# A change to a kernel

A Trainium2 kernel in Tile. Each change is traced through the code before it is run; then its result is given, and at the end why.

## The inputs

From the reference program:

~~~python
D_MODEL = 1024
BATCH = 1
SEQ = 1024
DEPTH = 1
HEAD_DIM = 64
NSA_HEADS = 8
NSA_KV = 2
NSA_REP = NSA_HEADS // NSA_KV
RWKV_HEADS = 8
NSA_WIDTH = NSA_HEADS * HEAD_DIM
RWKV_WIDTH = RWKV_HEADS * HEAD_DIM
MIX_WIDTH = NSA_WIDTH + RWKV_WIDTH
KV_WIDTH = NSA_KV * HEAD_DIM
ROPE_DIM = HEAD_DIM // 4
ROPE_THETA = 500000.0
CMP_BLOCK = 32
CMP_STRIDE = 16
CMP_HIDDEN = 256
SEL_BLOCK = 64
SEL_TOPK = 8
WINDOW = 512
Q_BLOCK = 128
DECAY_RANK = 64
ICLR_RANK = 64
RWKV_SHIFT_WIDTH = 3 * RWKV_WIDTH + DECAY_RANK + ICLR_RANK
IN_SIZES = (NSA_WIDTH, KV_WIDTH, KV_WIDTH, KV_WIDTH, KV_WIDTH, KV_WIDTH, KV_WIDTH,
            3 * NSA_HEADS, NSA_WIDTH, RWKV_SHIFT_WIDTH, RWKV_WIDTH)
IN_WIDTH = sum(IN_SIZES)
SCALE = HEAD_DIM ** -0.5
RMS_EPS = 1e-6
GN_EPS = 64e-5
NEG_INF = -1e30
FORCE_BONUS = 1e3
kernel_name = "hymba_nsa_rwkv7_hybrid"
_drawn_inputs = setup_inputs
def setup_inputs(seed: int = 0) -> dict:
    key = jax.random.key(seed)
    ks = jax.random.split(key, 24)
    f32 = jnp.float32
    def nrm(k, shape, scale):
        return jax.random.normal(k, shape, f32) * scale
    L = DEPTH
    return {
        "x": nrm(ks[0], (BATCH, SEQ, D_MODEL), 1.0),
        "norm_g": 1.0 + nrm(ks[1], (L, D_MODEL), 0.05),
        "w_in": nrm(ks[2], (L, D_MODEL, IN_WIDTH), D_MODEL ** -0.5),
        "cmp_pos_k": nrm(ks[3], (L, CMP_BLOCK, HEAD_DIM), 0.1),
        "cmp_w1_k": nrm(ks[4], (L, CMP_BLOCK * HEAD_DIM, CMP_HIDDEN), (CMP_BLOCK * HEAD_DIM) ** -0.5),
        "cmp_w2_k": nrm(ks[5], (L, CMP_HIDDEN, HEAD_DIM), CMP_HIDDEN ** -0.5),
        "cmp_pos_v": nrm(ks[6], (L, CMP_BLOCK, HEAD_DIM), 0.1),
        "cmp_w1_v": nrm(ks[7], (L, CMP_BLOCK * HEAD_DIM, CMP_HIDDEN), (CMP_BLOCK * HEAD_DIM) ** -0.5),
        "cmp_w2_v": nrm(ks[8], (L, CMP_HIDDEN, HEAD_DIM), CMP_HIDDEN ** -0.5),
        "shift_mu": jax.random.uniform(ks[9], (L, RWKV_SHIFT_WIDTH), f32),
        "decay_w0": jax.random.uniform(ks[10], (L, RWKV_WIDTH), f32, -4.0, 1.0),
        "decay_up": nrm(ks[11], (L, DECAY_RANK, RWKV_WIDTH), 0.1 * DECAY_RANK ** -0.5),
        "iclr_a0": nrm(ks[12], (L, RWKV_WIDTH), 0.5),
        "iclr_up": nrm(ks[13], (L, ICLR_RANK, RWKV_WIDTH), 0.5 * ICLR_RANK ** -0.5),
        "k_k": 0.85 + nrm(ks[14], (L, RWKV_WIDTH), 0.05),
        "k_a": 1.0 + nrm(ks[15], (L, RWKV_WIDTH), 0.05),
        "r_k": nrm(ks[16], (L, RWKV_WIDTH), 0.1),
        "gn_w": 1.0 + nrm(ks[17], (L, RWKV_WIDTH), 0.05),
        "gn_b": nrm(ks[18], (L, RWKV_WIDTH), 0.02),
        "w_out": nrm(ks[19], (L, MIX_WIDTH, D_MODEL), MIX_WIDTH ** -0.5),
        "final_g": 1.0 + nrm(ks[20], (D_MODEL,), 0.05),
    }
def setup_inputs(seed=0):
    import zlib
    import numpy as np
    out = dict(_drawn_inputs(seed))
    spreads = {}
    factors = {'cmp_pos_k': 8.0,
     'cmp_w1_k': 3.713,
     'cmp_w2_k': 3.753,
     'cmp_pos_v': 6.011,
     'decay_up': 8.0,
     'k_k': 6.378,
     'k_a': 2.952,
     'gn_w': 3.099,
     'gn_b': 7.681}
    for name, (base, spread) in spreads.items():
        noise = np.random.default_rng([zlib.crc32(name.encode()), seed]).standard_normal(out[name].shape)
        drawn = base * np.exp(spread * noise) if base else spread * noise
        out[name] = __import__('jax').numpy.asarray(drawn.astype(out[name].dtype))
    for name, factor in factors.items():
        out[name] = (out[name] * factor).astype(out[name].dtype)
    return out
~~~

## The kernel

This version passes the check below. Parts that the changes do not touch are left out, as marked.

~~~python
import math
from contextlib import ExitStack
import numpy as np
import concourse.bass as bass
import concourse.tile as tile
from concourse import mybir
from concourse.masks import make_identity
FT = mybir.dt.float32
FR = mybir.dt.float32r
BF = mybir.dt.bfloat16
I32 = mybir.dt.int32
AF = mybir.ActivationFunctionType
OP = mybir.AluOpType
# ... lines 14 to 16 left out
S = 1024
D = 1024
# ... lines 19 to 23 left out
def shape_constants():
# ... lines 25 to 28 left out
    inv = f32(500000.0) ** (-np.arange(half, dtype=f32) / f32(half))
# ... lines 30 to 63 left out
def trunk_kernel(ctx, tc, x, norm_g, w_in, cmp_pos_k, cmp_w1_k, cmp_w2_k, cmp_pos_v, cmp_w1_v,
# ... lines 65 to 67 left out
    V, A, G, T = nc.vector, nc.scalar, nc.gpsimd, nc.tensor
    def plain(a):
        return a.bitcast(FT) if a.dtype == FR else a
    def dma(o, i):
        return nc.sync.dma_start(plain(o), plain(i))
# ... lines 73 to 75 left out
    def pool(stack, name, side=None, space=None, bufs=1):
        kw = dict(name=name, bufs=bufs, reuse_waits="tile")
# ... lines 78 to 81 left out
        return stack.enter_context(tc.tile_pool(**kw))
    const = ctx.enter_context(tc.tile_pool(name="const", bufs=1, side="left"))
    small = ctx.enter_context(tc.tile_pool(name="small", bufs=2, side="left"))
    dram = ctx.enter_context(tc.tile_pool(name="dram", bufs=1, space=DRAM))
    proj_stack, start_stack, rwkv_stack, elem_stack = (ExitStack() for _ in range(4))
    pj = pool(proj_stack, "pj", "left")
# ... lines 88 to 90 left out
    def st(dt=FT, name="st"):
        return pj.tile([128, 512], dt, tag="st", name=name, bufs=3)
    def mm(o, l, r, start=True, stop=True):
        return T.matmul(o, l, r, start=start, stop=stop)
# ... lines 95 to 155 left out
        V.tensor_scalar(ii, v.bitcast(I32), 1, None, op0=OP.arith_shift_right)
# ... lines 157 to 173 left out
    dQ = dram.tile([512, S], FT, name="dQ")
    dU = dram.tile([128, 3, 512], FR, name="dU")
    dG = dram.tile([2, 40, S], FR, name="dG")
    dQH = dram.tile([512, S], FR, name="dQH")
    dQL = dram.tile([512, S], FR, name="dQL")
    dKH = [dram.tile([128, S], FR, name=f"dKH{b}") for b in range(2)]
    dKL = [dram.tile([128, S], FR, name=f"dKL{b}") for b in range(2)]
    dKC = [dram.tile([128, S], FT, name=f"dKC{b}") for b in range(2)]
    dKF = [dram.tile([128, S], FT, name=f"dKF{b}") for b in range(2)]
# ... lines 183 to 190 left out
    wv = w_in.rearrange("l (k p) c -> p (l k) c", p=128)
    gt = const.tile([128, 8, 24], FT, name="gt")
    def start_stage():
        sp = pool(start_stack, "start", "right")
# ... lines 195 to 201 left out
        wh, wl = [], []
        raws = []
        for q in range(4):
            dma(xts[q + 1], xr[q + 1])
            raw = sp.tile([128, 2, 280], FT, name=f"vr{q}")
# ... lines 207 to 215 left out
        for raw in raws:
# ... lines 217 to 223 left out
        for t in range(8):
            xt = xts[t]
# ... lines 226 to 241 left out
            pv = p.rearrange("p (k t) -> p k t", t=128)
            A.activation(hh[half][:, :, o], pv, AF.Copy)
            V.tensor_tensor(hl[half][:, :, o], pv, hh[half][:, :, o].bitcast(FT), op=OP.subtract)
        for t in range(8):
            half, o = t // 4, slice((t % 4) * 128, (t % 4) * 128 + 128)
            if t == 5:
                prepare_constants(prow)
                G.tensor_copy(pair01, pair)
            p = psJ("pv")
            for k in range(8):
                a, b = hh[half][:, k, o], hl[half][:, k, o]
                mm(p[:, :280], a, wh[k], start=(k == 0), stop=False)
                mm(p[:, :280], b, wh[k], start=False, stop=False)
                mm(p[:, :280], a, wl[k], start=False, stop=(k == 7))
            vs_ = st()
            A.activation(vs_[:, 0:256], p[:, 0:256], AF.Copy)
# ... lines 258 to 260 left out
        V.tensor_scalar(gt, gt, 0.5, 0.5, op0=OP.mult, op1=OP.add)
        up = sp.tile([128, 3, 512], FR, name="up")
        for i in range(2):
            A.activation(up[:, i, :], ups[i], AF.Copy)
            r = slice(i * 64, i * 64 + 64)
            G.tensor_tensor(up[r, 2, :], ups[i][r], up[r, i, :].bitcast(FT), op=OP.subtract)
        dma(dU, up)
        ar_ = sp.tile([40, 2, S], FT, name="augr")
        dma(ar_, aug.rearrange("b p t -> p b t"))
# ... lines 270 to 320 stand in the diff
        def through(self, name):
            last = [g.name for g in self.groups].index(name)
            while self.at < last or (self.at == last and self.gen is not None):
                self.step(1)
    def shifted(i, outs):
        last = []
        def use(p, half):
            mt = pj.tile([128, 513], FT, tag="mt", name="mt", bufs=1)
            if half == 0:
                G.memset(mt[:, 0:1], 0.0)
            else:
                G.tensor_copy(mt[:, 0:1], last[0])
            A.activation(mt[:, 1:513], p, AF.Copy, scale=mu(i))
            if half == 0:
                last.append(small.tile([128, 1], FT, tag="last", name="last"))
                G.tensor_copy(last[0], mt[:, 512:513])
            V.scalar_tensor_tensor(outs[half], p, omm(i), mt[:, 0:512], op0=OP.mult, op1=OP.add)
        return use
    wS = pj.tile([128, S], FR, name="wS")
    aS = pj.tile([128, S], FR, name="aS")
    up_f = {}
    state = [None]
    HP = [slice(0, 64), slice(64, 128)]
    OP_ = [slice(64, 128), slice(0, 64)]
    def r2(name, bufs, shape=(128, 512), dt=FT):
        return rw.tile(list(shape), dt, tag=name, name=name, bufs=bufs)
    def e2(name, bufs, shape=(128, 512)):
        return re.tile(list(shape), FT, tag=name, name=name, bufs=bufs)
    def s2t():
        return e2("s2", 5)
    def psb1(tag, bufs=1):
        return lambda name: rps.tile([128, 512], FT, tag=tag, name=name, bufs=bufs)
    psE, psB, psN, psC, psY = psb1("E"), psb1("B", 2), psb1("N"), psb1("C"), psb1("Y")
    def v3(t, n=64):
        return t.rearrange("p (c t) -> p c t", t=n)
    FI = (slice(0, 256), slice(256, 512))
    def wkv_load(n):
        fp, qd = n // 4, n % 4
        ts_ = slice(qd * 256, qd * 256 + 256)
        rkv = [e2("mix" + "rkv"[i], 2) for i in range(3)]
        for i in range(3):
            dma(rkv[i].rearrange("p (f t) -> p f t", f=2),
                dM[i].rearrange("f p t -> p f t")[:, 2 * fp:2 * fp + 2, ts_])
        if qd == 0:
            up_f[fp] = rw.tile([128, 3, 256], FR, tag="up", name="up", bufs=1)
            dma(up_f[fp], dU[:, :, fp * 256:fp * 256 + 256])
        U[n] = dict(rkv=rkv)
    def wkv_elementwise(n):
        fp, qd = n // 4, n % 4
        r, k, v = U[n]["rkv"]
        hs = slice(qd * 256, qd * 256 + 256)
        up = up_f[fp]
        sq = s2t()
        for fi in range(2):
            A.activation(sq[:, FI[fi]], k[:, FI[fi]], AF.Square, scale=kkc(2 * fp + fi))
        p = psE("pss")
        for c in range(4):
# ... lines 378 to 383 stand in the diff
        p = psE("pw")
        for fi in range(2):
            fs = slice(fi * 128, fi * 128 + 128)
            mm(p[:, FI[fi]], up[:, 0, fs], wS[:, hs], stop=False)
            mm(p[:, FI[fi]], up[0:64, 2, fs], wS[0:64, hs], start=False)
        cum = s2t()
        for fi in range(2):
# ... lines 391 to 401 stand in the diff
            mm(p[:, FI[fi]], up[:, 1, fs], aS[:, hs], stop=False)
            mm(p[:, FI[fi]], up[64:128, 2, fs], aS[64:128, hs], start=False)
        th = s2t()
        for fi in range(2):
            A.activation(th[:, FI[fi]], p[:, FI[fi]], AF.Tanh, bias=ha0(2 * fp + fi), scale=0.5)
        yield
        pn = psE("pn")
        for c in range(4):
            T.transpose(pn[:, c * 128:(c + 1) * 128], rn[:, c * 128:(c + 1) * 128], ident)
        kkn = s2t()
        for fi in range(2):
            V.scalar_tensor_tensor(kkn[:, FI[fi]], k[:, FI[fi]], kkc(2 * fp + fi), pn[:, FI[fi]],
# ... lines 414 to 438 stand in the diff
        U[n].update(ar=ar, bk=bk, PC=PC, v=v, dg=dg)
        yield
        p = psE("pbon")
        mm(p, ones2, rk)
        sv = s2t()
        V.tensor_tensor(sv, p, v, op=OP.mult)
        dma(dS[n], sv)
        yield
    def wkv_products(n):
        u = U[n]
        ar, bk, v = u["ar"], u["bk"], u["v"]
        g = [r2(f"g{e}", 3, (128, 8, 2, 64)) for e in range(2)]
        cr = r2("cr", 1, (128, 8, 32))
        dA = dram.tile([2, 2, 8, 32, 32], FT, tag="dA", name="dA", bufs=2)
        dT = dram.tile([2, 2, 8, 32, 32], FT, tag="dT", name="dT", bufs=2)
        for q in range(2):
            p = [psB("pp"), psB("pp")]
            for c in range(4):
                for e in range(2):
                    l = bk[HP[e], q * 4 + c, e:e + 2, :].rearrange("p a t -> p (a t)")
                    mm(p[e][:, c * 128:(c + 1) * 128], l, ar[HP[e], q * 4 + c, :, :])
            for e in range(2):
                V.tensor_tensor(g[e][:, q * 4:q * 4 + 4].rearrange("p c a t -> p c (a t)"),
                                p[e].rearrange("p (c t) -> p c t", t=128),
                                pair01.unsqueeze(1).to_broadcast([128, 4, 128]), op=OP.mult)
            yield
        b2 = bk[:, :, 0:2, :].rearrange("p c a t -> p c (a t)")
        V.tensor_tensor(b2, b2, u["PC"].unsqueeze(2).to_broadcast([128, 8, 128]), op=OP.mult)
        b3 = bk[64:128, :, 2, :]
        G.tensor_tensor(b3, b3, u["PC"][64:128].unsqueeze(2).to_broadcast([64, 8, 64]), op=OP.mult)
        for e in range(2):
# ... lines 470 to 473 left out
            dma(g[e][HP[e], :, 0, :], ar[HP[e], :, 0, :])
        la = r2("la", 1, (128, 32, 32))
        for q in range(4):
            dma(la[q * 32:(q + 1) * 32], dA.rearrange("e b c s t -> (e b c) s t"))
        lt = r2("lt", 1, (128, 8, 32))
        dma(lt.rearrange("p a b -> p (a b)"), misc[:, M_LANE:M_END])
        tmp = r2("ltmp", 1, (128, 80))
        tt = r2("tt", 2, (128, 8, 64))
        yield
        for e in range(2):
            G.memset(tt[e * 64 + 32:e * 64 + 64, :, 0:32], 0.0)
        for j in range(31):
            m, n = j // 4 + 1, 31 - j
            tv = tmp[:, :m * n].rearrange("p (m n) -> p m n", n=n)
            G.tensor_tensor(tv, la[:, j:j + 1, j + 1:].to_broadcast([128, m, n]),
                            lt[:, :m, j:j + 1].to_broadcast([128, m, n]), op=OP.mult)
            G.tensor_tensor(lt[:, :m, j + 1:], lt[:, :m, j + 1:], tv, op=OP.add)
# ... lines 491 to 497 left out
                    dT[e, b].rearrange("c s t -> s c t"))
        u.update(g=g, tt=tt, cr=cr)
        yield
    def wkv_values(n):
        u = U[n]
# ... lines 503 to 508 stand in the diff
                T.transpose(p[e][:, c * 64:(c + 1) * 64],
                            bk[HP[e], c, e:e + 2, :].rearrange("p a t -> p (a t)"), ident[HP[e], HP[e]])
        for e in range(2):
            A.activation(bt[e].rearrange("p a b -> p (a b)"), p[e], AF.Copy)
        yield
        p = psB("pvt")
        for c in range(8):
            for e in range(2):
                mm(p[OP_[e], c * 64:(c + 1) * 64], v[HP[e], c * 64:(c + 1) * 64], center[HP[e], HP[e]])
        for e in range(2):
            A.activation(x1[e][OP_[e]].rearrange("p a b -> p (a b)"), p[OP_[e]], AF.Copy)
        u.update(x1=x1, bt=bt)
        yield
    def wkv_inverse(n):
        u = U[n]
        tt, cr = u["tt"], u["cr"]
        t11 = r2("t11", 1, (128, 8, 32))
        for e in range(2):
            rows = slice(e * 64, e * 64 + 32)
            V.transpose(t11[rows], tt[rows, :, 0:32])
        yield
        p = psN("px")
        for c in range(8):
            for e in range(2):
                rows, orow = slice(e * 64, e * 64 + 32), slice(e * 64 + 32, e * 64 + 64)
                mm(p[orow, c * 32:(c + 1) * 32], cr[rows, c, :], t11[rows, c, :])
        xs = t11
        for e in range(2):
            orow = slice(e * 64 + 32, e * 64 + 64)
            A.activation(xs[orow].rearrange("p a b -> p (a b)"), p[orow, :256], AF.Copy)
        yield
        p = psN("pt12")
        for c in range(8):
            for e in range(2):
                rows, orow = slice(e * 64, e * 64 + 32), slice(e * 64 + 32, e * 64 + 64)
                mm(p[rows, c * 32:(c + 1) * 32], xs[orow, c, :], tt[orow, c, 32:64])
        for e in range(2):
            rows = slice(e * 64, e * 64 + 32)
            V.tensor_copy(tt[rows, :, 32:64], p[rows, :256].rearrange("p (c t) -> p c t", t=32))
        yield
    def wkv_chain(n):
# ... lines 550 to 558 stand in the diff
            pc = psC("pc")
            pv = pc[:, 0:384].rearrange("p (f w) -> p f w", w=192)
            z = small.tile([128, 2, 64], FT, tag="z", name="z", bufs=1)
# ... lines 562 to 568 stand in the diff
                   stop=False)
            yield
            for fi, e in pairs:
                mm(pv[HP[e], fi, 64:128], tt[HP[e], sl[fi], :], z[HP[e], fi, :])
            to, at_ = (x1, c + 1) if c < 3 else (U[n + 1]["x1"], 0) if qd < 3 else (None, 0)
            if to:
# ... lines 575 to 589 stand in the diff
                   stop=(fi == 1))
            if c == 3:
                sq, y = r2("nq", 1), r2("ny", 1)
                A.activation(sq, py, AF.Square)
                for fi in range(2):
                    A.activation(y[:, FI[fi]], py[:, FI[fi]], AF.Copy, scale=gnw(2 * fp + fi))
                u.update(sq=sq, y=y)
            yield
    def wkv_norm(n):
        u = U[n]
        fp, qd, sq, y = n // 4, n % 4, u["sq"], u["y"]
        p = psN("pvar")
        for c in range(4):
# ... lines 603 to 608 stand in the diff
        pn = psN("pyn")
        for c in range(4):
            T.transpose(pn[:, c * 128:(c + 1) * 128], rs[:, c * 128:(c + 1) * 128], ident)
        sv = r2("nq", 1)
        dma(sv, dS[n])
        V.tensor_tensor(y, y, pn, op=OP.mult)
        for fi in range(2):
            V.scalar_tensor_tensor(y[:, FI[fi]], y[:, FI[fi]], gnb(2 * fp + fi), sv[:, FI[fi]],
                                   op0=OP.add, op1=OP.add)
        dma(dY.rearrange("f p t -> p f t")[:, 2 * fp:2 * fp + 2, qd * 256:qd * 256 + 256],
            y.rearrange("p (f t) -> p f t", f=2))
        yield
    def silu2(dst):
        def use(p, half):
            o = st(name="silu")
            A.activation(o, p, AF.Tanh, scale=0.5)
            V.scalar_tensor_tensor(o, o, 1.0, p, op0=OP.add, op1=OP.mult)
            dma(dst[:, half * 512:half * 512 + 512], o)
        return use
    def split_out(scale, dfull, dh, dl, rows0):
        def use(p, half):
            hs = slice(half * 512, half * 512 + 512)
            a, ah, al = st(FT, "spa"), st(FR, "sph"), st(FR, "spl")
            A.activation(a, p, AF.Copy, scale=scale)
            A.activation(ah, a, AF.Copy)
            V.tensor_tensor(al, a, ah.bitcast(FT), op=OP.subtract)
            dma(dfull[rows0:rows0 + 128, hs], a)
            for e in range(2):
                r = slice(e * 64 + 16, e * 64 + 64)
# ... lines 638 to 641 left out
    def rotate(n, srcs, dhs, dls):
        rows = 16 * n
        ct, sn = c4([128, S], FT, "ropc"), c4([128, S], FT, "rops")
        for i, tb in enumerate((ct, sn)):
            dma(tb[:rows], rope[i:i + 1].to_broadcast([n, 16, S]))
        a, w = c4([128, S], FT, "ropa"), c4([128, S], FT, "ropw")
        per = n // len(srcs)
        for i, sr in enumerate(srcs):
            v = sr.rearrange("(h d) t -> h d t", d=64)
            dma(a[i * per * 16:(i + 1) * per * 16], v[:, 0:16, :])
            for h in range(per):
                o = (i * per + h) * 16
                dma(w[o:o + 8], v[h, 8:16, :])
                dma(w[o + 8:o + 16], v[h, 0:8, :])
        yield
        G.tensor_tensor(a[:rows], a[:rows], ct[:rows], op=OP.mult)
        G.tensor_tensor(w[:rows], w[:rows], sn[:rows], op=OP.mult)
        yield
        G.tensor_tensor(a[:rows], a[:rows], w[:rows], op=OP.add)
        h_, l_ = c4([128, S], FR, "roph"), c4([128, S], FR, "ropl")
        G.tensor_copy(h_[:rows], a[:rows])
        yield
        G.tensor_tensor(l_[:rows], a[:rows], h_[:rows].bitcast(FT), op=OP.subtract)
        for i in range(len(srcs)):
            for d, t in ((dhs[i], h_), (dls[i], l_)):
                dma(d.rearrange("(h d) t -> h d t", d=64)[:, 0:16, :],
                    t[i * per * 16:(i + 1) * per * 16])
        yield
    def compress(b, w1, w2):
        kc = []
        for g in range(2):
            k2 = c4([128, S], FT, "kc2")
            dma(k2[0:64, :], dKC[b][g * 64:g * 64 + 64, :])
            dma(k2[64:128, 0:1023], dKC[b][g * 64:g * 64 + 64, 1:1024])
            kc.append(k2.rearrange("p (b s) -> p s b", s=16))
        w1v = w1.rearrange("l (u p) c -> p (l u) c", p=128)
        w2t = cp.tile([128, 2, 64], FT, tag="w2", name="w2", bufs=1)
        dma(w2t, w2.rearrange("l (n p) d -> p (l n) d", p=128))
        s2 = cp.tile([128, 2, 126], FT, tag="cs2", name="cs2", bufs=1)
        def load(q):
            wt = c4([128, 4, 256], FT, "w1")
            dma(wt, w1v[:, q * 4:q * 4 + 4, :])
            return wt
        def pick(q):
# ... lines 686 to 702 stand in the diff
            wt = ready.pop(0)
            for u in range(4):
                for n in range(2):
                    mm(p[:, n * 126:n * 126 + 126], wt[:, u, n * 128:(n + 1) * 128],
                       xt[:, u].rearrange("p g b -> p (g b)"), start=(q == 0 and u == 0 and n == 0),
# ... lines 708 to 715 stand in the diff
        V.scalar_tensor_tensor(s2, s2, 1.0, p2, op0=OP.add, op1=OP.mult)
        yield
        p = psE("pcm2")
        if b == 0:
            G.memset(kcD, 0.0)
            for n in range(2):
                for e in range(2):
                    mm(p[e * 64:e * 64 + 64, :126], w2t[:, n, :], s2[:, n, :], start=(n == 0),
                       stop=(n == 1))
            for e in range(2):
                es = slice(e * 64, e * 64 + 64)
                A.activation(kcD[es, :, e, 0:63], p[es, :126].rearrange("p (g b) -> p g b", g=2),
                             AF.Copy, scale=0.5)
        else:
            V.memset(vc, 0.0)
            for n in range(2):
                for g in range(2):
                    mm(p[g * 64:g * 64 + 63, :64], s2[:, n, g * 63:g * 63 + 63], w2t[:, n, :],
                       start=(n == 0), stop=(n == 1))
            for g in range(2):
                A.activation(vc[g * 64:g * 64 + 63, :], p[g * 64:g * 64 + 63, :64], AF.Copy, scale=0.5)
        yield
    K1, K2, vt = {}, {}, []
    def load_keys(b):
        for g in range(2):
            gs = slice(g * 64, g * 64 + 64)
            k1 = ka.tile([128, S], FR, name=f"k1{b}{g}")
            dma(k1[0:64, :], dKH[b][gs, :])
            G.tensor_copy(k1[64:128, :], k1[0:64, :].bitcast(FT))
            K1[b, g] = k1
        for g in range(2):
            gs = slice(g * 64, g * 64 + 64)
            k2 = ka.tile([104, S], FR, name=f"k2{b}{g}")
# ... lines 749 to 755 left out
    def load_queries(i, n):
        L = {"n": n}
# ... lines 758 to 762 left out
        L["q1"] = aq.tile([128, 8, 128], FR, tag="q1", name="q1", bufs=2)
        dma(L["q1"][0:64], hv)
        dma(L["q1"][64:128], lv)
        for b in range(2):
            L["q2", b] = aq.tile([104, 8, 128], FR, tag="q2", name="q2", bufs=3)
            if n == 0:
                G.tensor_copy(L["q2", b][0:64], L["q1"][0:64].bitcast(FT))
            else:
                dma(L["q2", b][0:64], hv)
        return L
    def compressed(i, L):
        p = psM("pcs")
        mm(p, identb, cmb[:, i:i + 1, :].to_broadcast([128, 8, 64]), stop=False)
        for j in range(4):
            mm(p[:, j * 128:(j + 1) * 128], L["qt"][:, j, :],
# ... lines 778 to 781 left out
        V.tensor_reduce(m8, s8, axis=AX.X, op=OP.max)
        pe = h2("pc", 2, (128, 8, 64))
        V.tensor_tensor(pe, s8, m8.unsqueeze(2).to_broadcast([128, 8, 64]), op=OP.subtract)
        A.activation(pe, pe, AF.Exp)
        z8 = sm.tile([128, 8], FT, tag="z8", name="z8")
        V.tensor_reduce(z8, pe, axis=AX.X, op=OP.add)
        V.reciprocal(z8, z8)
        if i == 0:
            V.tensor_scalar(z8, z8, row31, None, op0=OP.mult)
        gv = gt[:, i, :].rearrange("p (h b) -> p h b", b=3)[:, :, 0]
        pw = h2("pc", 2, (128, 4, 2, 64))
# ... lines 793 to 799 stand in the diff
            b4 = sp[:, :, 0:64].rearrange("p g (j k) -> p g j k", k=4)
            im = sm.tile([128, 2, 16], FT, tag="im", name="im")
            hf_ = sm.tile([128, 2, 16], FT, tag="imh", name="imh")
            V.tensor_reduce(im, a4[:, :, :, 0:3], axis=AX.X, op=OP.add)
            V.tensor_tensor(hf_, a4[:, :, :, 3], b4[:, :, :, 3], op=OP.add)
            V.scalar_tensor_tensor(im, hf_, 0.5, im, op0=OP.mult, op1=OP.add)
            V.tensor_tensor(im, im, impb[:, (i - 4) * 16:(i - 3) * 16].unsqueeze(1)
                            .to_broadcast([128, 2, 16]), op=OP.add)
# ... lines 808 to 819 left out
        V.tensor_tensor(pw.rearrange("p r g c -> p g r c"), pe.rearrange("p (g r) c -> p g r c", g=2),
                        pg.rearrange("p (g r) -> p g r", g=2).unsqueeze(3)
                        .to_broadcast([128, 2, 4, 64]), op=OP.mult)
# ... lines 823 to 838 left out
    def row_max(i, b, L):
        k0 = span(i, b)
# ... lines 841 to 843 left out
        q1 = L["q1"]
# ... lines 845 to 880 left out
        V.tensor_tensor(L["q2", b][64:104], p[64:104, None, :128].to_broadcast([40, 8, 128]),
                        rowsel[64:104, :].unsqueeze(2).to_broadcast([40, 8, 128]), op=OP.mult)
        yield
    def row_max_pieces(i, b):
        k0 = span(i, b)
# ... lines 886 to 890 left out
    class Branch:
# ... lines 892 to 909 left out
        def values(self, kt):
            if kt == 0:
                self.po = psO("po")
            pr = self.pr.pop(kt)
            for g in range(2):
                mm(self.po[g * 64:g * 64 + 64, :], vt[self.b][:, self.k0 + kt, g * 64:g * 64 + 64],
                   pr[:, g * 512:(g + 1) * 512], start=(kt == 0), stop=(kt == self.nk - 1))
            if kt == 0:
                self.acc = pr
            else:
                s = a2("acc", 2, (128, 1024)) if kt == 1 else self.acc
                G.tensor_tensor(s, self.acc, pr, op=OP.add)
                self.acc = s
            if kt == self.nk - 1:
                self.ps = a2("pos", 1)
                A.activation(self.ps, self.po, AF.Copy)
# ... lines 926 to 963 left out
    def load_w_out():
        wn = w_out.rearrange("l (n x) c -> (l n) x c", x=512)
        for k in (4, 5, 6, 7, 0, 1, 2, 3):
            raw = f4([128, D], FT, "wor")
            if k < 4:
                for g in range(2):
                    r0 = g * 256 + k * 64
# ... lines 971 to 991 left out
        G.tensor_tensor(yr, yr, sr, op=OP.mult)
        A.activation(yr, yr, AF.Copy, scale=0.5)
        split_mix(i, 4, yr)
    def output(i, tags=(0, 0)):
        mh, ml = mix[i]
        xt = f4([128, D], FT, "xt")
# ... lines 998 to 1037 left out
    def g_wda():
        ts = [None, None]
        sh = shifted(12, ts)
        def use(p, half):
            t = ts[half] = st()
            sh(p, half)
            hs = slice(half * 512, half * 512 + 512)
            lo = st(FR)
            A.activation(t[0:64], t[0:64], AF.Tanh)
            for r, o, d in ((HP[0], HP[1], wS), (HP[1], HP[0], aS)):
                A.activation(d[r, hs], t[r], AF.Copy)
                V.tensor_tensor(lo[r], t[r], d[r, hs].bitcast(FT), op=OP.subtract)
                dma(d[o, hs], lo[r])
        return Group("wda", [(C_WD, 128, 0)], use)
    def g_gr(f):
        return Group(f"gr{f}", [(C_GR + f * 128, 128, 0)], silu2(dSR[f]))
    def g_kc(b):
        def use(p, half):
            a = st(name="kca")
            A.activation(a, p, AF.Copy)
            dma(dKC[b][:, half * 512:half * 512 + 512], a)
        return Group(f"kc{b}", [((C_KC, C_VC)[b], 128, 0)], use)
    def g_k(b):
        return Group(("ks", "kw")[b], [((C_KS, C_KW)[b], 128, 0)], split_out(1.0, dKF[b], dKH[b], dKL[b], 0))
    def g_q(r):
        return Group(f"q{r}", [(C_Q + r * 128, 128, 0)], split_out(0.125, dQ, dQH, dQL, r * 128))
    def g_gn(r):
        return Group(f"gn{r}", [(C_GN + r * 64, 64, 0), (C_GN + 256 + r * 64, 64, 64)], silu2(dSG[r]))
    groups = ([g_wda()] + [g_rkv(f, i) for f in range(4) for i in range(3)] + [g_kc(0), g_kc(1)]
              + [g_k(0), g_k(1)] + [g_q(r) for r in range(4)] + [g_gn(r) for r in range(4)]
# ... lines 1068 to 1078 stand in the diff
            for _ in gen:
                pass
    def weave(n, sides, quota):
        chain = wkv_chain(n)
        for j in range(12):
            with tc.high_priority(offset=200000):
                next(chain)
            filler.step(quota // 2)
            for gen in sides.get(j, ()):
                piece(gen)
            filler.step(quota - quota // 2)
        whole(chain)
# ... lines 1091 to 1095 left out
    cmp_stack = ExitStack()
    def c4(shape, dt, name):
        return cp.tile(shape, dt, tag="c4", name=name, bufs=6)
    def load_masks():
        for h, (m, src) in enumerate(((maskb.rearrange("p a b -> p (a b)"), 0),
                                      (cmb.rearrange("p a b -> p (a b)"), L_CM))):
            lc = st(name="lc")
            dma(lc, late[:, src:src + 512])
            G.tensor_copy(m, lc)
    def open_keys():
        nonlocal cp
        elem_stack.close()
        cp = pool(cmp_stack, "cp", "right")
    cp = None
    filler.through("v1")
    wkv_load(0)
    wkv_load(1)
# ... lines 1113 to 1184 stand in the diff
    sm = pool(ctx, "sm", "right", bufs=2)
    ps = pool(ctx, "ps2", "right", PSUM)
    def psb(tag, bufs):
        return lambda name: ps.tile([128, 512], FT, tag=tag, name=name, bufs=bufs)
    psT, psS, psM = psb("T", 2), psb("S", 2), psb("M", 2)
    PEQ = {mybir.EngineType.PE}
    nmt = [[ka.tile([128, 104], FT, name=f"nm{b}{j}") for j in range(2)] for b in range(2)]
    for b in range(2):
        for j in range(2):
            G.memset(nmt[b][j][:, 0:96], 0.0)
# ... lines 1195 to 1197 left out
    G.memset(ones64, 1.0)
    keep = ka.tile([128, L_END - L_IMP], FT, name="keep")
    impb, row31, rowsel = keep[:, 0:64], keep[:, 64:65], keep[:, 65:73]
    aq_stack = ExitStack()
    aq = pool(aq_stack, "aq", "right")
    def h2(name, bufs, shape=(128, 512)):
        return aq.tile(list(shape), FT, tag=name, name=name, bufs=bufs)
    TILES = (1, 5, 4, 3, 6, 2, 7, 0)
    with tc.manual_schedule(engines=PEQ):
        L = load_queries(TILES[0], 0)
# ... lines 1208 to 1212 left out
        comp, rm0, rm1 = compressed(TILES[0], L), row_max(TILES[0], 0, L), row_max(TILES[0], 1, L)
        filler.step(36)
        for gen, n in ((comp, 10), (rm0, 5), (rm0, 5), (comp, 5), (rm0, 5), (rm0, 5), (comp, 5),
                       (rm1, 5), (rm1, 5), (rm1, 5), (rm1, 5), (rm0, 8), (rm1, 0)):
            next(gen)
            filler.step(n)
        for gen in (comp, rm0, rm1):
# ... lines 1220 to 1222 left out
    at = pool(ctx, "at", "left")
# ... lines 1224 to 1227 left out
        return pso.tile([128, 512], FT, tag="P", name=name, bufs=1)
    def a2(name, bufs, shape=(128, 512)):
        return at.tile(list(shape), FT, tag=name, name=name, bufs=bufs)
    def f4(shape, dt, name):
        return at.tile(shape, dt, tag="f4", name=name, bufs=2)
    def w4(shape, dt, name):
        return at.tile(shape, dt, tag="w4", name=name, bufs=16)
# ... lines 1235 to 1237 left out
    class Side:
        def __init__(self):
            self.pieces = []
        def add(self, gen, n, start=0.0, stop=1.0):
            for k in range(n):
                self.pieces.append((start + (stop - start) * (k + 0.5) / n, len(self.pieces), gen))
        def at(self, gen, steps, nk):
# ... lines 1245 to 1251 left out
    def run(br, side):
        for kt in range(br.nk):
            br.scores(kt)
            late_values.append((br, kt))
            side.emit((kt + 0.6) / br.nk)
            if len(late_values) > 1:
                u, k = late_values.pop(0)
                u.values(k)
            side.emit((kt + 1) / br.nk)
    before = None
    wout = load_w_out()
    with tc.manual_schedule(engines=PEQ):
        for n, i in enumerate(TILES):
# ... lines 1265 to 1268 left out
            for b in range(2):
                side = Side()
# ... lines 1271 to 1288 left out
            L = L1
# ... lines 1290 to 1302 left out
def kernel(**inputs):
# ... lines 1304 to 1308 left out
    for name in _INS + _CONST:
        a = np.ascontiguousarray(given[name])
        arrays[f"in_{name}_dram"] = a
        args.append(nc.dram_tensor(f"in_{name}_dram", a.shape, mybir.dt.from_np(a.dtype),
                                   kind="ExternalInput").ap())
    for i, (shape, dtype) in enumerate(_OUTS):
        dt = mybir.dt.from_np(np.dtype(dtype))
        args.append(nc.dram_tensor(f"out_{i}_dram", shape, dt, kind="ExternalOutput").ap())
# ... lines 1317 to 1321 left out
~~~

## The check

Each version is built for the chip and then run in the instruction-level simulator with its race detector on. The run must end, and the outputs must be finite and agree with the reference within bounds. A version can fail by a data race, a semaphore race, a deadlock, NaN or inf, wrong values, a read of memory that it has not written, or a refusal by the build. The simulator fills memory that was never written with NaN and refuses most reads of bytes that still belong to an earlier tile. Tile gives a tile its slot at its first write; tiles of one tag take their slots in the order in which the code first writes them, while other ready work may be reordered; a deadlock over slots is found when the kernel is built.

## Change 1, to the kernel above

~~~diff
--- before.py
+++ after.py
@@ -270,51 +270,65 @@
         ag = sp.tile([40, 2, S], FR, name="aug")
         A.activation(ag, ar_, AF.Copy)
         dma(dG.rearrange("b p t -> p b t"), ag)
-    def load_w(pieces, name, q):
-        ks = slice(4 * q, 4 * q + 4)
-        raw = pj.tile([128, 4, 128], FT, tag="wr", name=name + "r", bufs=1)
-        for src, n, dst in pieces:
-            dma(raw[:, :, dst:dst + n], wv[:, ks, src:src + n])
-        wh = pj.tile([128, 4, 128], FR, tag="wh", name=name + "h", bufs=3)
-        wl = pj.tile([128, 4, 128], FR, tag="wl", name=name + "l", bufs=3)
-        A.activation(wh, raw, AF.Copy)
-        V.tensor_tensor(wl, raw, wh.bitcast(FT), op=OP.subtract)
-        return wh, wl
+    def behind(later, earlier):
+        if earlier is not None:
+            tc.add_manual_dep(later.ins, earlier.ins.name,
+                              mybir.DependencyInfo(mybir.DependencyClass.Sync,
+                                                   mybir.DependencyReason.DATA), reason="buffer")
+        return later
     class Group:
         def __init__(self, name, pieces, use):
             self.name, self.pieces, self.use, self.w = name, pieces, use, []
-        def load(self, n):
-            while len(self.w) < n:
-                self.w.append(load_w(self.pieces, self.name, len(self.w)))
+        def fetch(self, q, after=None):
+            ks = slice(4 * q, 4 * q + 4)
+            self.raw = pj.tile([128, 4, 128], FT, tag="wr", name=self.name + "r", bufs=1)
+            for src, n, dst in self.pieces:
+                behind(dma(self.raw[:, :, dst:dst + n], wv[:, ks, src:src + n]), after)
+        def split(self, after=None):
+            wh = pj.tile([128, 4, 128], FR, tag="wh", name=self.name + "h", bufs=3)
+            wl = pj.tile([128, 4, 128], FR, tag="wl", name=self.name + "l", bufs=3)
+            behind(A.activation(wh, self.raw, AF.Copy), after)
+            self.w.append((wh, wl))
+            return behind(V.tensor_tensor(wl, self.raw, wh.bitcast(FT), op=OP.subtract), after)
         def run(self):
             for half in range(2):
                 p = psJ("p_" + self.name)
                 for k in range(8):
                     wh, wl = (t[:, k % 4, :] for t in self.w[k // 4])
                     a, b = hh[half][:, k, :], hl[half][:, k, :]
-                    mm(p, wh, a, start=(k == 0), stop=False)
-                    yield
-                    mm(p, wl, a, start=False, stop=False)
-                    yield
-                    mm(p, wh, b, start=False, stop=(k == 7))
+                    yield mm(p, wh, a, start=(k == 0), stop=False)
+                    yield mm(p, wl, a, start=False, stop=False)
+                    ins = mm(p, wh, b, start=False, stop=(k == 7))
                     if k == 7:
                         self.use(p, half)
-                    yield
+                    yield ins
     class Filler:
         def __init__(self, groups):
-            self.groups, self.at, self.gen = groups, -1, None
+            self.groups, self.at, self.gen, self.i, self.cut = groups, -1, None, 0, None
+        def weights(self, ins):
+            if self.at + 1 == len(self.groups):
+                return
+            g = self.groups[self.at + 1]
+            if self.i == 2:
+                g.fetch(0, self.cut)
+            elif self.i == 22:
+                g.fetch(1, g.split(ins))
+            elif self.i == 40:
+                self.cut = g.split(ins)
         def step(self, n):
             while n and self.at < len(self.groups):
                 if self.gen is None:
                     self.at += 1
                     if self.at == len(self.groups):
                         return
-                    self.groups[self.at].load(2)
-                    for g in self.groups[self.at + 1:self.at + 2]:
-                        g.load(1)
-                    self.gen = self.groups[self.at].run()
+                    if self.at == 0:
+                        for q in range(2):
+                            self.groups[0].fetch(q)
+                            self.cut = self.groups[0].split()
+                    self.gen, self.i = self.groups[self.at].run(), 0
                 try:
-                    next(self.gen)
+                    self.weights(next(self.gen))
+                    self.i += 1
                     n -= 1
                 except StopIteration:
                     self.gen = None
@@ -378,6 +392,7 @@
             mm(p[:, 2 * c:2 * c + 2], sq[:, c * 128:(c + 1) * 128], mi[:, 0:128:64])
         ss = small.tile([128, 8], FT, tag="kss", name="kss")
         V.tensor_scalar(ss, p[:, :8], 1e-24, None, op0=OP.max)
+        yield
         rn = s2t()
         rsqrt(small, ss, 8, "krs", v3(rn))
         yield
@@ -391,11 +406,11 @@
             A.activation(cum[:, FI[fi]], p[:, FI[fi]], AF.Tanh, bias=hw0(2 * fp + fi), scale=0.5)
         V.tensor_scalar(cum, cum, -0.5 * DECAY, -0.5 * DECAY, op0=OP.mult, op1=OP.add)
         V.tensor_tensor_scan(cum, rst, cum, 0.0, op0=OP.mult, op1=OP.add)
+        yield
         P = s2t()
         A.activation(P, cum, AF.Exp)
         iP = s2t()
         A.activation(iP, cum, AF.Exp, scale=-1.0)
-        yield
         p = psE("pa_")
         for fi in range(2):
             fs = slice(fi * 128, fi * 128 + 128)
@@ -414,25 +429,28 @@
                                    op0=OP.mult, op1=OP.mult)
         ar = r2("ar", 3, (128, 8, 2, 64))
         bk = e2("bk", 1, (128, 8, 3, 64))
-        kk3, P3, iP3, th3 = v3(kkn), v3(P), v3(iP), v3(th)
+        kk3, P3, iP3 = v3(kkn), v3(P), v3(iP)
         V.scalar_tensor_tensor(ar[:, :, 0, 1:], kk3[:, :, 1:], -1.0, P3[:, :, :63],
                                op0=OP.mult, op1=OP.mult)
         A.activation(ar[:, :, 0, 0:1], kk3[:, :, 0:1], AF.Copy, scale=-1.0)
+        G.tensor_tensor(ar[:, :, 1, :], v3(r), P3, op=OP.mult)
+        yield
+        th3 = v3(th)
         V.scalar_tensor_tensor(kkn, th, 1.0, kkn, op0=OP.add, op1=OP.mult)
         V.scalar_tensor_tensor(bk[:, :, 0, :], kk3, 0.5, iP3, op0=OP.mult, op1=OP.mult)
         for fi in range(2):
             V.tensor_scalar(th[:, FI[fi]], th[:, FI[fi]], ka2(2 * fp + fi), ka1(2 * fp + fi),
                             op0=OP.mult, op1=OP.add)
         G.tensor_tensor(th, th, k, op=OP.mult)
+        A.activation(bk[64:128, :, 2, :], bk[64:128, :, 0, :], AF.Copy)
+        yield
         V.tensor_tensor(bk[:, :, 1, :], th3, iP3, op=OP.mult)
-        A.activation(bk[64:128, :, 2, :], bk[64:128, :, 0, :], AF.Copy)
-        G.tensor_tensor(ar[:, :, 1, :], v3(r), P3, op=OP.mult)
+        PC = small.tile([128, 8], FT, tag="PC", name="PC", bufs=4)
+        V.tensor_copy(PC, P3[:, :, 63])
         rk = s2t()
         for fi in range(2):
             V.scalar_tensor_tensor(rk[:, FI[fi]], r[:, FI[fi]], rkc(2 * fp + fi), th[:, FI[fi]],
                                    op0=OP.mult, op1=OP.mult)
-        PC = small.tile([128, 8], FT, tag="PC", name="PC", bufs=4)
-        V.tensor_copy(PC, P3[:, :, 63])
         dg = r2("dg", 3, (128, 8, 64))
         G.tensor_tensor(dg, id2.unsqueeze(1).to_broadcast([128, 8, 64]),
                         PC.unsqueeze(2).to_broadcast([128, 8, 64]), op=OP.mult)
@@ -503,6 +521,9 @@
         bk, v = u["bk"], u["v"]
         x1 = [r2(f"x1{e}", 2, (128, 8, 64)) for e in range(2)]
         bt = [r2(f"bt{e}", 2, (128, 8, 64)) for e in range(2)]
+        if n % 4 == 0:
+            for e in range(2):
+                G.memset(x1[e][HP[e], 0:8:4, :], 0.0)
         p = [psB("pbt"), psB("pbt")]
         for c in range(8):
             for e in range(2):
@@ -550,9 +571,6 @@
         u = U[n]
         fp, qd = n // 4, n % 4
         g, x1, bt, tt, ar, dg = (u[k] for k in ("g", "x1", "bt", "tt", "ar", "dg"))
-        if qd == 0:
-            for e in range(2):
-                G.memset(x1[e][HP[e], 0:8:4, :], 0.0)
         py = psY("py")
         pairs = [(fi, e) for fi in range(2) for e in range(2)]
         for c in range(4):
@@ -562,7 +580,7 @@
             sl = (c, 4 + c)
             for fi, e in pairs:
                 mm(pv[HP[e], fi, 0:64], g[e][:, sl[fi], 0, :], x1[e][:, sl[fi], :])
-            V.tensor_copy(z, pv[:, :, 0:64])
+            gate["V"] = V.tensor_copy(z, pv[:, :, 0:64])
             for fi, e in pairs:
                 o = slice(sl[fi] * 64, sl[fi] * 64 + 64)
                 mm(py[HP[e], o], x1[e][HP[e], sl[fi], :], ar[HP[e], sl[fi], 1, :], start=(fi == 0),
@@ -575,15 +593,15 @@
                 for fi, e in pairs:
                     mm(pv[HP[e], fi, 128:192], dg[HP[e], sl[fi], :], x1[e][HP[e], sl[fi], :],
                        start=(fi == 0), stop=False)
-            V.tensor_copy(x1[0][HP[0], c:8:4, :], pv[HP[0], :, 64:128])
-            A.activation(x1[1][HP[1], c:8:4, :], pv[HP[1], :, 64:128], AF.Copy)
+            gate["V"] = V.tensor_copy(x1[0][HP[0], c:8:4, :], pv[HP[0], :, 64:128])
+            gate["A"] = A.activation(x1[1][HP[1], c:8:4, :], pv[HP[1], :, 64:128], AF.Copy)
             yield
             if to:
                 for fi, e in pairs:
                     mm(pv[HP[e], fi, 128:192], bt[e][:, sl[fi], :], x1[e][:, sl[fi], :],
                        start=False, stop=(fi == 1))
-                V.tensor_copy(to[0][HP[0], at_:8:4, :], pv[HP[0], :, 128:192])
-                A.activation(to[1][HP[1], at_:8:4, :], pv[HP[1], :, 128:192], AF.Copy)
+                gate["V"] = V.tensor_copy(to[0][HP[0], at_:8:4, :], pv[HP[0], :, 128:192])
+                gate["A"] = A.activation(to[1][HP[1], at_:8:4, :], pv[HP[1], :, 128:192], AF.Copy)
             for fi, e in pairs:
                 o = slice(sl[fi] * 64, sl[fi] * 64 + 64)
                 mm(py[HP[e], o], x1[e][:, sl[fi], :], g[e][:, sl[fi], 1, :], start=False,
@@ -603,6 +621,7 @@
             mm(p[:, 2 * c:2 * c + 2], sq[:, c * 128:(c + 1) * 128], mi[:, 0:128:64])
         vv = small.tile([128, 8], FT, tag="yss", name="yss")
         V.tensor_scalar(vv, p[:, :8], 1.0 / 64, 64e-5, op0=OP.mult, op1=OP.add)
+        yield
         rs = r2("nq", 1)
         rsqrt(small, vv, 8, "yrs", v3(rs))
         yield
@@ -686,17 +705,13 @@
             xt = cp.tile([128, 4, 2, 63], FT, tag="xc", name="xc", bufs=1)
             uh, o = q // 2, (q % 2) * 8
             pos = cols[:, 41 + 16 * b + 4 * q:45 + 16 * b + 4 * q]
-            for g in range(2):
-                V.tensor_tensor(xt[:, :, g, :], kc[g][:, o:o + 8:2, uh:uh + 63],
-                                pos.unsqueeze(2).to_broadcast([128, 4, 63]), op=OP.add)
+            for g, en in enumerate((V, G)):
+                en.tensor_tensor(xt[:, :, g, :], kc[g][:, o:o + 8:2, uh:uh + 63],
+                                 pos.unsqueeze(2).to_broadcast([128, 4, 63]), op=OP.add)
             return xt
-        yield
-        ready = [load(0)]
-        yield
-        ready.append(load(1))
+        ready = [load(q) for q in range(4)]
         yield
         xt = pick(0)
-        ready.append(load(2))
         yield
         p = psE("pcm")
         for q in range(4):
@@ -708,8 +723,6 @@
                        stop=(q == 3 and u == 3 and n == 1))
             if q < 3:
                 xt = pick(q + 1)
-                if q == 0:
-                    ready.append(load(3))
                 yield
         p2 = p[:, 0:252].rearrange("p (n c) -> p n c", n=2)
         A.activation(s2, p2, AF.Tanh, scale=0.5)
@@ -793,7 +806,7 @@
         if i >= 4:
             V.tensor_tensor(pe, pe, z8.unsqueeze(2).to_broadcast([128, 8, 64]), op=OP.mult)
             sp = sm.tile([128, 2, 68], FT, tag="sp", name="sp")
-            V.memset(sp[:, :, 0:4], 0.0)
+            tc.keep_in_program_order(V.memset(sp[:, :, 0:4], 0.0))
             V.tensor_reduce(sp[:, :, 4:68], pe.rearrange("p (g r) c -> p g c r", g=2),
                             axis=AX.X, op=OP.add)
             a4 = sp[:, :, 4:68].rearrange("p g (j k) -> p g j k", k=4)
@@ -1068,11 +1081,15 @@
               + [g_gr(r) for r in range(4)])
     groups = {g.name: g for g in groups}
     filler = Filler([groups[n] for n in
-                     ("wda r0 r1 k0 k1 v0 v1 kc0 kc1 r2 k2 r3 k3 v2 v3 ks kw q0 q1 q2 q3 "
+                     ("wda r0 r1 k0 k1 v0 v1 r2 k2 r3 k3 v2 v3 kc0 kc1 ks kw q0 q1 q2 q3 "
                       "gn1 gn0 gn2 gn3 gr0 gr1 gr2 gr3").split()])
     U = {}
+    gate = {}
     def piece(gen):
-        with tc.high_priority(offset=100000):
+        with ExitStack() as s_:
+            s_.enter_context(tc.high_priority(offset=100000))
+            for ins in gate.values():
+                s_.enter_context(tc.issue_after(ins.ins))
             return next(gen, None)
     def whole(gen):
         with tc.high_priority(offset=100000):
@@ -1113,72 +1130,83 @@
     whole(wkv_elementwise(0))
     whole(wkv_products(0))
     whole(wkv_values(0))
-    filler.through("kc0")
+    filler.through("r2")
     whole(wkv_elementwise(1))
-    filler.through("kc1")
+    filler.through("k2")
     prod = wkv_products(1)
     whole(prod)
-    filler.through("r2")
+    filler.through("r3")
     whole(wkv_inverse(0))
-    filler.through("k2")
+    filler.through("k3")
     load_masks()
-    with tc.manual_schedule(engines={mybir.EngineType.PE, mybir.EngineType.Pool}):
+    E = mybir.EngineType
+    with tc.manual_schedule(engines={E.PE, E.Pool}):
         keys = []
+        nxt_elem = wkv_load(2) or wkv_elementwise(2)
+        def call(f):
+            f()
+            yield
         for n in range(8):
             sides = {}
             def side(gen, *steps):
                 for j in steps:
                     sides.setdefault(j, []).append(gen)
+            elem = nxt_elem
+            if n < 7:
+                side(wkv_values(n + 1), 0, 1)
+                inv = wkv_inverse(n + 1)
+            if n < 6:
+                side(elem, *((0, 1, 2, 3, 3, 4, 5, 8) if n == 0 else (0, 1, 2, 3, 4, 5, 8)))
+            if 0 < n < 7:
+                side(prod, 0, 1, 2, 3, 4, 5)
             if n > 0:
-                side(wkv_norm(n - 1), 0, 3)
-            if 0 < n < 7:
-                side(prod, 0, 1, 2, 3, 4, 5, 6)
+                side(wkv_norm(n - 1), 0, 2, 4)
+            if n < 6:
+                prod = wkv_products(n + 2)
+                side(prod, 6, 7, 7, 10, 11)
+            if n < 5:
+                def ahead(n=n):
+                    if n == 1:
+                        filler.through("v3")
+                    wkv_load(n + 3)
+                nxt_elem = wkv_elementwise(n + 3)
+                side(call(ahead), 6)
+                side(nxt_elem, 11)
             if n < 7:
-                side(wkv_values(n + 1), 0, 1, 1)
-                side(wkv_inverse(n + 1), 9, 10, 11)
-            if n < 6:
-                if n == 2:
-                    filler.through("v3")
-                wkv_load(n + 2)
-                elem = wkv_elementwise(n + 2)
-                prod = wkv_products(n + 2)
-                side(elem, 0, 1, 2, 3, 8)
-                side(prod, 6, 7, 7, 11)
+                side(inv, 9, 10, 11)
             if n == 6:
-                filler.through("q3")
-                def first():
-                    open_keys()
-                    keys.append(rotate(4, dKF, dKH, dKL))
-                    next(keys[0])
-                    keys.append(compress(0, cmp_w1_k, cmp_w2_k))
-                    next(keys[1])
-                    yield
+                side(call(open_keys), 1)
+                def comp(b, w1, w2):
+                    keys.append(compress(b, w1, w2))
+                    next(keys[-1])
+                def rot(*a):
+                    keys.append(rotate(*a))
+                    next(keys[-1])
                 def nxt(k):
-                    next(keys[k])
-                    yield
-                def new(g):
-                    keys.append(g)
-                    next(g)
-                    yield
-                side(first(), 1)
-                for k, j in ((0, 4), (0, 5), (1, 5), (0, 6), (1, 6), (1, 7), (1, 8), (1, 9), (1, 10),
-                             (1, 11)):
-                    side(nxt(k), j)
+                    side(call(lambda: next(keys[k])), j)
+                side(call(lambda: comp(0, cmp_w1_k, cmp_w2_k)), 1)
+                for j in (4, 6, 7, 8, 9, 10):
+                    nxt(0)
+                side(call(lambda: comp(1, cmp_w1_v, cmp_w2_v)), 9)
+                j = 11
+                nxt(1)
             if n == 7:
-                side(nxt(1), 0)
-                side(new(rotate(8, [dQ], [dQH], [dQL])), 0)
-                side(new(compress(1, cmp_w1_v, cmp_w2_v)), 1)
-                for k, j in ((3, 2), (2, 3), (3, 3), (2, 4), (3, 4), (2, 5), (3, 5), (3, 6), (3, 7),
-                             (3, 8), (3, 9)):
-                    side(nxt(k), j)
+                for j in (0, 1, 2, 3, 4):
+                    nxt(1)
+                side(call(lambda: rot(4, dKF, dKH, dKL)), 1)
+                for j in (5, 6, 7):
+                    nxt(2)
+                side(call(lambda: (filler.through("q3"), rot(8, [dQ], [dQH], [dQL]))), 7)
+                for j in (9, 10, 11):
+                    nxt(3)
             weave(n, sides, (7, 7, 7, 8, 8, 8, 7, 7)[n])
         for g in keys:
             assert next(g, None) is None
         norm = wkv_norm(7)
         next(norm)
-        filler.step(6)
         next(norm)
-        whole(norm)
+        filler.step(12)
+        next(norm)
     cmp_stack.close()
     rwkv_stack.close()
     ka = pool(ctx, "ka", "right")
~~~

### Trace

1. Hunks in diff order.
 - `load_w` becomes `Group.fetch`/`split`, with manual Sync edges from `behind`. Tags `wr` (1), `wh`/`wl` (3).
 - `Filler` gains `i`, `cut` and `weights`, and calls fetch/split at i = 2, 22, 40.
 - `wkv_elementwise`: yields added or moved, statements reordered. Tag `s2` (5), `bk` (1), PSUM `E` (1).
 - `wkv_values`: takes over the `x1` memset from `wkv_chain`.
 - `wkv_chain`: records `gate["V"]`, `gate["A"]`.
 - `wkv_norm`: one more yield. Tag `nq` (1), PSUM `N` (1).
 - `compress`: all four `w1` loads at once, one `pick` half on Pool. Tags `c4` (6), `xc` (1).
 - `compressed`: `tc.keep_in_program_order` around the memset.
 - Filler order: `kc0 kc1` moved behind `v3`.
 - `piece`: `issue_after` every gate instruction.
 - Main loop: new step tables, early load and first elementwise step, `keys` order changed.

2. Weights. A group yields 2·8·3 = 48 times, i = 0..47. At i=2 `fetch(0, self.cut)` fills `raw`; at i=22 `g.fetch(1, g.split(ins))` evaluates the split first, so it reads half 0 of the weights (q = 0) before `self.raw` is replaced; at i=40 the second split runs. Do three `wh` slots suffice? The running group holds two, so the split at 22 takes the third. The split at 40 needs `w[0]` of the running group, last read in half 1, k=3, i = 24+11 = 35. That mm is traced earlier, so the slot comes free. Group 0 does fetch, split, fetch, split before its first mm. For the last group `self.at + 1 == len(self.groups)` returns. Both pieces of a `gn` group land in one `raw`. Every manual edge runs from a later-traced to an earlier-traced instruction, so these edges by themselves form no cycle, taking `from_inst` as the dependent one, as the call's names suggest.

3. Elementwise steps. Yields: after `ss`, after `rsqrt`, after the scan, after `th`, after `ar`, after the `bk` copy, after `U[n].update`, after `dma(dS[n], sv)`: eight. At n=0 the table (0,1,2,3,3,4,5,8) has eight; later n has one at 11 of the previous trip plus seven. `U[n].update` is step 7, at j=5, and `wkv_products(n + 2)` first reads `ar` at j=6: closed.
 Slots of `s2`: when `kkn` is written, `rn`, `P`, `iP`, `th`, `kkn` are live, five; `sq` is dead after `pss` and `cum` after `iP`. `rk` comes after `kkn` and `rn` died. The next `sq` comes at j=11, after `sv` at j=8. PSUM `E` has the same spacing: `pbon` j=8, `pss` j=11.

4. Is `bk(n+2)` written while `bk(n+1)` is wanted? Its first write is step 6, j=4; the last printed read is the transposes of `wkv_values(n + 1)` at j=0. Closed. The A copy into slot 2 and the reuse of `kkn` have ordinary tracked dependences; `th3` is assigned before its use.

5. `ahead` calls `wkv_load(n + 3)` at j=6 with mix bufs=2, so it takes the slot of load n+1. `v(n+1)` is last read in values step 2, j=1. `up` (1): load 4 falls in trip n=1, j=6; `elem(3)` used `up_f[0]` at steps 3 and 4, j=1 and 2. Closed. For load 4, `dM` of r2..v3 must exist: see step 8.

6. Products. Old steps: 4 then 7, total 11; new: 5 (6,7,7,10,11) then 6 (0..5), total 11. Step 4 moves from j=11 to j=10 and starts with `G.memset(tt...)` on Pool, which is in program order. `tt` has 2 slots, so `tt(n+2)` needs that of `tt(n)`. Does chain n still read it? The chain's c=3 takes j=9,10,11, and its `tt` mm sits after the first yield, at j=10; `next(chain)` is traced ahead of the pieces. So the Pool waits only on an earlier PE instruction: no cycle. `cr` (1) is first written in omitted lines; the `g` overwrite in step 3 suggests step 3, which stays at j=7, but its writer is not printed.

7. Values: two yields, sides 0,1. Memset `x1[e][HP[e], 0:8:4, :]` covers slices 0 and 4 of the state half; the A copy fills `OP_[e]`. So both halves exist before chain 0 and chain 4; chain 3 has `to` None for c=3, so nothing else seeds chain 4. `x1(4)` is allocated at n=3, after chain 2 is traced whole. Norm: three yields, sides 0,2,4, and three `next(norm)` at the end; `nq` runs sq, rs, sv, then sq of the next chain at j=11. `N` is used by norm to j=4 and by inverse from j=9. Inverse(n+1) follows products' last step at j=5.

8. The `filler.through("q3")` ahead of the key work is gone from n=6. Is `dKC` or `dKF` written when read? After `through("k3")` the filler stands one yield into `v2`; call that 1. Ends: v2 48, v3 96, kc0 144, kc1 192, ks 240, kw 288, q3 480. Trips add 12·quota: 84, 84, 84, 96, 96, 96, 84: totals 85, 169, 253, 349, 445, 541, 625. Load 4 at n=1, j=6 stands at 85+45 = 130 > 96. `compress(0)` at n=6 and `rot(4,...)` at n=7 come past 541 > 288, and rot(8) past 480. All producers are traced first.

9. Compress counts: yields after loads, pick(0), q=0,1,2, `s2`, last: seven. comp(0): j=1,4,6,7,8,9,10 = 7. comp(1): n=6 j=9, 11, then n=7 j=0..4 = 7. rotate has four: rot4 j=1,5,6,7; rot8 j=7,9,10,11. The final assert holds. `keys` indices: 0, 1, 2 = rot4, 3 = rot8; list order at j=9 (nxt(0), then comp(1)) and j=7 (nxt(2), then rot8) is right. `nxt` reads the enclosing `j` and the current `side`; the lambda's `k` is a parameter.

10. `c4` with 6 slots. comp(0): two `k2` + four `w1` = 6. comp(1) takes all six at j=9, after q=3's mm traced in the same j. rot4 at n=7 j=1 writes four tiles while comp(1) still holds `k2` (pick(3), j=2) and `w1` 2 and 3 (mm at j=2 and 3). These first writes are DMAs, on a queue not under manual order, so they can be held while filler weight loads go ahead. rot4's first Pool instruction is at j=5, behind the Pool half of pick(3): no cycle on Pool or PE.
 `w2` (1): comp(1) loads it at n=6 j=9 while comp(0) reads it at j=10. The PE order puts that read before any read of the new tile, so again only a DMA waits. `xc`: pick(0) of comp(1) at j=11 follows q=3's mm at j=9. `E`: no elementwise at n=6 or later; pcm2(0) at j=10 precedes pcm(1) in n=7.

11. `open_keys` at n=6 j=1 is listed after values(7) step 2, the last read of `v`, so `re` closes after its users. The Pool half of `pick` is fp32 SBUF only, legal under the Trainium skill's GPSIMD page, which bars PSUM. Gate edges are on one engine, towards earlier instructions; the first trip's empty dict adds none before the chain step. What `keep_in_program_order` does is not printed; its argument is a V instruction just issued.

12. Forecast: no fault is established. The riskiest new accesses are the early `tt` memset, closed by the chain's `tt` mm traced first at j=10, and the `c4`/`w2` DMAs waiting on later PE work, closed by the unforced DMA queue. The remaining doubt is a slot deadlock there or an unseen `cr` write. The version is expected to pass.

Verdict before the run: it passes the check (chance of passing: 77 in 100).

### Result

The version passed the check. It also gave the right result on a Trainium2 chip.

## Why change 1 passed

A near version deadlocked:

~~~text
DeadlockException: Deadlock detected!
Tile ropl_6362 (needed by I-6388, InstTensorTensor from kernel.py::683) is waiting for a slot of tag 'c4' of pool 'cp' (bufs=6); all of that tag's slots are held by ropa_6166, ropa_6300, ropc_6296, roph_6361, rops_6297, ropw_6301.
If the tiles on a line above must be live at the same time, raise bufs= for their tag or give some of them another tag.
  line 1345, in kernel: with tile.TileContext(nc, schedule_with_timeline_sim=True) as tc:
~~~

From that version to this one:

~~~diff
--- before.py
+++ after.py
@@ -1197,6 +1197,6 @@
                 for j in (5, 6, 7):
                     nxt(2)
-                side(call(lambda: (filler.through("q3"), rot(8, [dQ], [dQH], [dQL]))), 4)
-                for j in (8, 9, 10):
+                side(call(lambda: (filler.through("q3"), rot(8, [dQ], [dQH], [dQL]))), 7)
+                for j in (9, 10, 11):
                     nxt(3)
             weave(n, sides, (7, 7, 7, 8, 8, 8, 7, 7)[n])
~~~

The easiest place to break is tag `c4`, six slots, where two `rotate` calls meet at n=7. Each call first writes four tiles by DMA. It adds `roph` by a Pool copy in its third step and `ropl` by a Pool subtract in its fourth.

`rot(4, ...)` runs its steps at j=1, 5, 6, 7. Since `nxt(2)` is listed for j=7 ahead of `side(call(lambda: (filler.through("q3"), rot(8, [dQ], [dQH], [dQL]))), 7)`, all six first writes of rot4 precede those of rot8. By then comp(1) has made its last `c4` reads, at j=2 and 3.

In the near version the same line ended in 4. Rot8's `ropc_6296`, `rops_6297`, `ropa_6300`, `ropw_6301` then came ahead of rot4's `roph_6361` and `ropl_6362`. With rot4's `ropa_6166` and `roph_6361` the six slots were full, and I-6388 (likely rot4's subtract) waited for a seventh. That subtract is what reads `ropa_6166` and `roph_6361`. Rot8's slots come free only after its Pool products at j=8, placed behind the subtract by `tc.manual_schedule(engines={E.PE, E.Pool})`.

The rule of first-write order comes from the check's text, the Pool order from the code, the full slots from the message.

The trace in hindsight. The forecast was right, but no step tested the overlap that the near version broke. Step 9 fixed the decisive order, "j=7 (nxt(2), then rot8)", only for `keys` indices. Step 10 tested rot4 against comp(1) and stopped at "These first writes are DMAs", true of rot4's first four tiles; `roph` and `ropl`, first written by Pool, were not tested.

Step 7 is false in "by inverse from j=9": `wkv_inverse` first calls `psN` after its first yield, so at j=10. Norm ends at j=4, so its conclusion stands. Step 3 is false in counting `rn` as live when `kkn` is written: its last readers are the transposes into `pn`, which `kkn` reads, so four tiles are live, and the bound of five still holds.

Step 6 left the writer of `cr` open and step 11 the effect of `keep_in_program_order`; both rested on lines not printed. The pass settles these and the slot doubt of step 12 for the build and the simulator.

To carry over. When generators sharing one tag are interleaved under a forced engine order, list the tag's first writes in code order, those by compute engines included. Check that no slot needed is freed only by an instruction that the forced order places behind the one that waits for it.
